# A change to a kernel

A Trainium2 kernel in raw Bass. Each change is traced through the code before it is run; then its result is given, and at the end why.

## The inputs

From the reference program:

~~~python
D_MODEL = 1024
BATCH = 1
SEQ = 1024
DEPTH = 1
HG_HEADS = 8
HG_KEY = 128
HG_VAL = D_MODEL // HG_HEADS
HG_FDIM = HG_HEADS * HG_KEY
HG_VDIM = HG_HEADS * HG_VAL
HG_CHUNK = 64
ATT_GROUPS = ((128, 1), (512, 4), (2048, 16))
N_GROUPS = 3
ATT_HEADS = 8
ATT_HEAD_DIM = 64
ATT_DIM = ATT_HEADS * ATT_HEAD_DIM
ROPE_THETA = 10000.0
N_BRANCH = 2
NORM_EPS = 1e-6
IN_SIZES = (HG_FDIM, HG_FDIM, HG_VDIM, HG_VDIM, 3 * N_GROUPS * ATT_DIM, ATT_DIM, N_BRANCH * D_MODEL)
IN_COLS = HG_FDIM * 2 + HG_VDIM * 2 + 3 * N_GROUPS * ATT_DIM + ATT_DIM + N_BRANCH * D_MODEL
IN_SPLITS = (HG_FDIM, 2 * HG_FDIM, 2 * HG_FDIM + HG_VDIM, 2 * HG_FDIM + 2 * HG_VDIM,
             2 * HG_FDIM + 2 * HG_VDIM + 3 * N_GROUPS * ATT_DIM,
             2 * HG_FDIM + 2 * HG_VDIM + 3 * N_GROUPS * ATT_DIM + ATT_DIM)
kernel_name = "hybrid_hgrn2_dilated_attn_gated_merge"
_drawn_inputs = setup_inputs
def setup_inputs(seed: int = 0) -> dict:
    key = jax.random.key(seed)
    ks = jax.random.split(key, 12)
    x = jax.random.normal(ks[0], (BATCH, SEQ, D_MODEL), jnp.float32)
    offsets = jax.random.randint(ks[1], (BATCH, 1), 0, 4096, dtype=jnp.int32)
    positions = offsets + jnp.arange(SEQ, dtype=jnp.int32)[None, :]
    norm_w = 1.0 + 0.02 * jax.random.normal(ks[2], (DEPTH, D_MODEL), jnp.float32)
    w_in = jax.random.normal(ks[3], (DEPTH, D_MODEL, IN_COLS), jnp.float32) * D_MODEL ** -0.5
    lb_logits = 0.5 * jax.random.normal(ks[4], (DEPTH + 1, HG_FDIM), jnp.float32)
    hgrn_norm_w = 1.0 + 0.02 * jax.random.normal(ks[5], (DEPTH, HG_VAL), jnp.float32)
    w_branch_a = jax.random.normal(ks[6], (DEPTH, HG_VDIM, D_MODEL), jnp.float32) * HG_VDIM ** -0.5
    w_branch_b = jax.random.normal(ks[7], (DEPTH, ATT_DIM, D_MODEL), jnp.float32) * ATT_DIM ** -0.5
    w_out = jax.random.normal(ks[8], (DEPTH, D_MODEL, D_MODEL), jnp.float32) * D_MODEL ** -0.5
    final_norm_w = 1.0 + 0.02 * jax.random.normal(ks[9], (D_MODEL,), jnp.float32)
    return {"x": x, "positions": positions, "norm_w": norm_w, "w_in": w_in, "lb_logits": lb_logits,
            "hgrn_norm_w": hgrn_norm_w, "w_branch_a": w_branch_a, "w_branch_b": w_branch_b,
            "w_out": w_out, "final_norm_w": final_norm_w}
def setup_inputs(seed=0):
    import zlib
    import numpy as np
    out = dict(_drawn_inputs(seed))
    spreads = {}
    factors = {'norm_w': 5.93, 'lb_logits': 3.166, 'hgrn_norm_w': 23.616, 'final_norm_w': 8.113}
    for name, (base, spread) in spreads.items():
        noise = np.random.default_rng([zlib.crc32(name.encode()), seed]).standard_normal(out[name].shape)
        drawn = base * np.exp(spread * noise) if base else spread * noise
        out[name] = __import__('jax').numpy.asarray(drawn.astype(out[name].dtype))
    for name, factor in factors.items():
        out[name] = (out[name] * factor).astype(out[name].dtype)
    return out
~~~

## The kernel

This version passes the check below. Parts that the changes do not touch are left out, as marked.

~~~python
import numpy as np
from contextlib import ExitStack
import concourse.bass as bass
from concourse import mybir
P = 128
D_MODEL = 1024
SEQ = 1024
KT = D_MODEL // P
HEADS = 8
NB = SEQ // P
HALF = SEQ // 2
GROUPS = 3
DILATIONS = (1, 4, 16)
PAIRS = 4
EDIM = 64
# ... lines 16 to 25 left out
def chunk_columns():
# ... lines 27 to 31 left out
    cols = []
# ... lines 33 to 51 left out
    after = np.where(s >= i, 0.0, NEG)
# ... lines 53 to 65 left out
def build(nc, d, out):
# ... lines 67 to 71 left out
    with ctx:
        sem = lambda name: ctx.enter_context(nc.semaphore(name))
        top = [0]
        def place(name, shape, dt=f32):
            n = int(np.prod(shape[1:])) * {f32: 4, f32r: 4, i32: 4, bf16: 2, u8: 1}[dt]
            t = nc.alloc_sbuf_tensor_at(name, shape, dt, offset=top[0])
            top[0] += (n + 31) // 32 * 32
            assert top[0] <= nc.sbuf_usable_end // 32 * 32, (name, top[0])
            return t
        top[0] = (nc.sbuf_base + 31) // 32 * 32
# ... lines 82 to 88 left out
        top[0] = w_hi_at
# ... lines 90 to 128 left out
        top[0] = sq_at
# ... lines 130 to 133 left out
        top[0] = late_base
# ... lines 135 to 139 left out
        x_rs = place("x_rs", [P, NB])
        level_in, mask_in = gg, vv
        pos_in, turns = sin_t, lf
        top[0] = phase_base
# ... lines 144 to 155 stand in the diff
        pt_at = top[0]
        pt = [place(f"pt{s}", [P, HALF]) for s in range(2)]
        acc = [place(f"acc{h}", [P, SEQ]) for h in range(2)]
        for name, g, h in (("k_sh", 1, 1), ("q_sh", 2, 0), ("q_sh", 2, 1), ("k_sh", 2, 0), ("k_sh", 2, 1)):
            place_side(name, g, h)
        part_at = top[0] - 4 * SEQ
        top[0] = pt_at
# ... lines 163 to 168 stand in the diff
        top[0] = phase_base
        ob_hi = place("ob_hi", [P, PAIRS, SEQ], f32r)
        ob_lo = place("ob_lo", [P, PAIRS, SEQ], f32r)
# ... lines 172 to 175 left out
        assert top[0] <= part_at
        top[0] = part_at
# ... lines 178 to 180 left out
        br_in = [cos_t, sin_t, zz[0], zz[1]]
        top[0] = phase_base
# ... lines 183 to 185 left out
        pa, pb, pc = (ctx.enter_context(nc.psum_tensor(n, [P, 2, HALF], f32)) for n in ("pa", "pb", "pc"))
# ... lines 187 to 192 left out
        const_in, lb_loaded, hg_loaded, pos_loaded, mask_loaded = (sem(n) for n in ("const_in", "lb_loaded", "hg_loaded", "pos_loaded", "mask_loaded"))
# ... lines 194 to 209 left out
        ors_done, on_done, oa_done = sem("ors_done"), sem("on_done"), sem("oa_done")
        sq_lo_done, oa_stored = sem("sq_lo_done"), sem("oa_stored")
        gate_stored = [sem(f"gate_stored{s}") for s in range(2)]
# ... lines 213 to 219 stand in the diff
        mx_made, mx_taken, mt_made, mt_taken = sem("mx_made"), sem("mx_taken"), sem("mt_made"), sem("mt_taken")
        m_stored, m_loaded, mj_done, shift_done = sem("m_stored"), sem("m_loaded"), sem("mj_done"), sem("shift_done")
        st_made, pt_done, pu_made = sem("st_made"), sem("pt_done"), sem("pu_made")
        ob_taken = sem("ob_taken")
# ... lines 224 to 237 left out
        first = lambda i: isinstance(i, int) and i == 0
        def value(eng, v):
            return v if isinstance(v, int) else eng.to_reg(v)
        UNITS = [(g, h, m) for g in range(GROUPS) for h in range(2) for m in range(4 if g < 2 else 2)]
        N_UNITS = len(UNITS)
        UNIT_SLOTS = {1: (0,), 2: (1, 2, 3), 3: (4, 5), 4: (6, 7), 5: (8, 9), 6: (10, 11), 7: (12, 13), 8: (14, 15),
                      9: (16, 17), 10: (18, 19)}
        SUM_AFTER = [1, 3, 5, 7, 9, 11, 13, 15, 16, 17, 18, 19]
        SUM_SLOTS = {3: (0,), 4: (1,), 5: (2,), 6: (3,), 7: (4,), 8: (5,), 9: (6,), 10: (7, 8), 11: (9, 10), 12: (11,)}
# ... lines 247 to 253 stand in the diff
        N_MAX = 2 * GROUPS * NB
        max_count = lambda u: 2 * u if u <= 16 else 32 + 4 * (u - 16)
        def branch_tiles(n):
            return slice(0, HEADS) if n % 2 == 0 else slice(PAIRS * (n // 2 % 2), PAIRS * (n // 2 % 2 + 1))
        def out_stage(c):
            return out_stages[c if c < 6 else c - 6][:]
        def max_bank(i, g, m):
            return pc if (g, m) == (2, 1) or (first(i) and m % 2) else pa
# ... lines 262 to 267 left out
        def max_queries(g, m):
            if g == 2:
                return [(4 * m + c, P * c, False) for c in range(4)]
            return [(c, 256 * (c % 2), c > 0 if g == 0 else c % 2 == 1) for c in (2 * m, 2 * m + 1)]
# ... lines 272 to 278 left out
        def _(sp):
# ... lines 280 to 286 left out
            for s, src in ((ident, "c_ident"), (norm_w, "norm_w")):
                sp.dma_start(s[:], d[src]).then_inc(const_in, 16)
# ... lines 289 to 299 left out
            def hgrn(i, prev, cur):
                for c in range(HG_CHUNKS):
                    if cur:
                        n = i * HG_CHUNKS + c
                        split = value(sp, n + 1)
                        sp.wait_ge(const_in, 32)
                        sp.wait_ge(w_lo_done, split)
                        sp.dma_start(w_stage[c % 2][:], d["w_in"][bass.ds(n + 2, 1)].rearrange("a p k c -> (a p) k c")).then_inc(w_loaded[c % 2], 16)
                    if prev and c == 1:
                        taken = value(sp, i * HG_CHUNKS)
                        sp.wait_ge(const_in, 32)
                        for s in range(2):
                            sp.wait_ge(z_taken[s], taken)
                        sp.dma_start(gate_d[1, bass.ds(i - 1, 1)].rearrange("a p t -> (a p) t"), gate[1][:]).then_inc(gate_stored[1], 16)
                    if prev and c == 4:
                        sp.wait_ge(const_in, 32)
                        sp.wait_ge(oa_done, i)
                        sp.dma_start(o_a_d[bass.ds(i - 1, 1)].rearrange("a p t -> (a p) t"), o_a[:]).then_inc(oa_stored, 16)
                    if cur and c == 5:
                        taken = value(sp, i * HG_CHUNKS + 5)
                        sp.wait_ge(const_in, 32)
                        for s in range(2):
                            sp.wait_ge(z_taken[s], taken)
                        sp.dma_start(gate_d[0, bass.ds(i, 1)].rearrange("a p t -> (a p) t"), gate[0][:]).then_inc(gate_stored[0], 16)
# ... lines 324 to 326 left out
            def load_stage(n, s):
# ... lines 328 to 330 left out
                        src = d["w_a"][n // 2] if n % 2 == 0 else d["w_b"][n // 2]
                    else:
                        src = d["w_out"][n - 16]
                    sp.dma_start(w_stage[s][:, 0:src.shape[1], :], src).then_inc(w_loaded[s], 16)
                else:
                    sp.dma_start(w_stage[s][:], d["w_in"][bass.ds(n, 1)].rearrange("a p k c -> (a p) k c")).then_inc(w_loaded[s], 16)
            def rows_to_queries(i):
                for g in range(GROUPS):
                    shifted = value(sp, 3 * i + g + 1)
                    sp.wait_ge(const_in, 32)
# ... lines 341 to 347 stand in the diff
                    if cur:
                        split = value(sp, n + 1)
                        sp.wait_ge(const_in, 32)
                        sp.wait_ge(w_lo_done, split)
                        load_stage(n + 2, c % 2)
                    if first(i) and c == 1:
                        for s in range(2):
                            sp.wait_ge(z_taken[s], N_HG)
                        sp.dma_start(gate_d[1, HEADS - 1], gate[1][:]).then_inc(gate_stored[1], 16)
                        sp.wait_ge(lvl_made, N_UNIT_HG * HEADS)
                    if prev and c == 0:
                        taken = value(sp, n)
                        sp.wait_ge(const_in, 32)
# ... lines 361 to 363 left out
                    if cur and c == 9:
                        if isinstance(i, int) and i == PAIRS - 1:
                            sp.wait_ge(rope_sum, 6 * PAIRS)
                            for t in range(2):
                                sp.dma_start(br_in[t][:], o_a_d[t]).then_inc(br_loaded[t], 16)
                        if first(i):
                            sp.wait_ge(oa_stored, 16 * HEADS)
                            for s in range(2):
                                sp.wait_ge(gate_stored[s], 16 * HEADS)
                        maxed = value(sp, i + 1)
                        sp.wait_ge(const_in, 32)
# ... lines 375 to 377 left out
                        sp.wait_ge(const_in, 32)
                        sp.wait_ge(m_stored, stored)
                        if prev:
                            kept = value(sp, 16 * i)
                            sp.wait_ge(const_in, 32)
                            sp.wait_ge(ob_stored, kept)
                        sp.dma_start(m_rows[:], m_d[bass.ds(i, 1)].rearrange("a (h g b) q -> (a h) g (b q)", h=2, g=GROUPS)).then_inc(m_loaded, 16)
                        rows_to_queries(i)
                    if cur and 1 <= c <= 6:
                        taken, rotated = value(sp, n), value(sp, i * 6 + c - 1)
                        sp.wait_ge(const_in, 32)
                        for s in range(2):
                            sp.wait_ge(z_taken[s], taken)
                        if c > 1:
                            sp.wait_ge(rope_sum, rotated)
                        elif prev:
                            kept = value(sp, 16 * i)
                            sp.wait_ge(const_in, 32)
                            sp.wait_ge(ag_stored, kept)
# ... lines 397 to 402 stand in the diff
                    if prev and cur and c == 7:
                        rotated = value(sp, i * 6 + 6)
                        sp.wait_ge(const_in, 32)
                        sp.wait_ge(rope_sum, rotated)
                        sp.dma_start(s_ag[:], ag_d[bass.ds(i - 1, 1)].rearrange("a p t -> (a p) t")).then_inc(ag_loaded, 16)
                    if prev and cur and c == 8:
                        done = value(sp, 2 * i)
                        sp.wait_ge(const_in, 32)
# ... lines 411 to 413 left out
            with sp.Fori(1, PAIRS - 1) as i:
                attention(i, True, True)
            attention(PAIRS - 1, True, True)
            for t in range(2, N_BR - 1):
                if t >= 4:
                    sp.wait_ge(br_lo_done, t - 3)
                if t == 2:
                    sp.wait_ge(avt_made, 3 * PAIRS)
                if t == 3:
                    sp.wait_ge(m_stored, 16 * PAIRS)
# ... lines 424 to 465 left out
        def _(pool):
            nc.gpsimd.memset(inv128[:].bitcast(f32), 1.0 / P).then_inc(init_done, 1)
            pool.wait_ge(const_in, 32)
# ... lines 469 to 479 left out
            def pad(part, what):
                pads[0] += 1
                nc.gpsimd.memset(part, what).then_inc(padded, 1)
                pool.wait_ge(padded, pads[0])
            pad(vb[:], 1.0)
            def pad_group(g):
# ... lines 486 to 492 stand in the diff
            pad_group(0)
            pool.wait_ge(oa_stored, 16 * HEADS)
            for s in range(2):
                pool.wait_ge(gate_stored[s], 16 * HEADS)
# ... lines 497 to 509 stand in the diff
                k, hf = u % KT, u // KT
                if u >= 4:
                    pe.wait_ge(h_lo_done, u - 3)
# ... lines 513 to 516 left out
            def keep_running(times):
                wide = inv128[:].rearrange("p (a c) -> p a c", a=1).to_broadcast([P, 4, P])
                for _ in range(times):
                    nc.tensor.matmul(pc[:, 0, :], inv128[:], wide, start=True, stop=True)
            pe.wait_ge(const_in, 32)
# ... lines 522 to 552 left out
            def level_product(i, j):
# ... lines 554 to 562 left out
                if j == 0:
                    for c in range(NB):
                        q_side = qq[:, P * c:P * c + P].rearrange("p (n two) -> p n two", two=2)[:, :, 1]
                        last = nc.tensor.matmul(dst[:, 64 * c:64 * c + 64], k_one[:, P * c:P * c + P], q_side, start=True, stop=True)
                else:
                    for a in range(NB // 2):
                        if j == 1:
                            k_side = k_even[:, P * a:P * a + P]
                            q_side = qq[:, 2 * P * a:2 * P * a + 2 * P].rearrange("p (n two) -> p n two", two=2)[:, :, 0]
                        else:
                            k_side, q_side = k_lv[j % 2][:, P * a:P * a + P], q_lv[j % 2][:, P * a:P * a + P]
# ... lines 574 to 619 left out
            def hgrn(i, prev, cur):
                for slot in range(2 * HG_CHUNKS):
                    if cur:
                        if not first(i) or slot >= 2:
                            project(i * HG_CHUNKS + slot // 2, slot // 2 % 2, slot % 2)
                        hgrn_cur(i, slot)
                    if prev:
                        hgrn_tail(i, slot)
            hgrn(0, False, True)
            with pe.Fori(1, HEADS) as i:
                hgrn(i, True, True)
            def maxima(i, g, m, h):
                u = 2 * (g * 4 + m) + h
# ... lines 633 to 659 stand in the diff
                if u == 0:
                    pe.wait_ge(shift_done, 3 * i)
                    pe.wait_ge(av_taken, i * 6)
                if u in (0, 8, 16):
                    pe.wait_ge(rows_in[g], i * 32)
                if u >= 2:
                    pe.wait_ge(pt_done, base + u - 1)
                pe.wait_ge(qk_lo_done, i * 4)
                pe.wait_ge(q_dupped, i * 4)
# ... lines 669 to 674 stand in the diff
                twice = lambda ap, n: ap.rearrange("p (a c) -> p a c", a=1).to_broadcast([P, n, ap.shape[1]])
                mask = twice(mask_b[:, 3 * P:4 * P], 4) if g == 2 else mask_b[:, 0:cols] if cols == 3 * P else twice(mask_b[:, 0:2 * P], 2)
                nc.tensor.matmul(bank, ident_b[:], mask, start=True, stop=False)
                for blk, at, n in units:
                    dst = pb[:, u % 2, at:at + P * n]
# ... lines 680 to 686 stand in the diff
                pe.wait_ge(pt_done, (i - 1) * N_UNITS + u + 1)
                made = (i - 1) * N_SUMS
                for blk, at, n in unit_keys(g, m):
                    for q in range(n):
                        bank = (blk + q) // 4
                        opens = (blk + q) % 4 == 0 and q == (1 if g == 0 and blk else 0)
                        closes = (blk + q) % 4 == 3 and q == 0
                        if opens:
                            k = (2 * g + h) * 2 + bank
                            if k >= 2:
                                pe.wait_ge(ob_taken, made + k - 1)
                        last = nc.tensor.matmul(pc[:, bank, P * ((blk + q) % 4):P * ((blk + q) % 4 + 1)], vb[:, g, blk, EDIM * h:EDIM * h + P],
                                                pt[u % 2][:, at + P * q:at + P * q + P], start=opens, stop=closes)
                last.then_inc(pu_made, 1)
            def attention(i, prev, cur):
                for slot in range(2 * AT_CHUNKS):
# ... lines 703 to 711 left out
                    if prev:
# ... lines 713 to 716 left out
                        if slot == 11:
                            weighted(i, N_UNITS - 1)
                    if not cur:
                        for hf in range(2):
                            if 3 <= slot < 7:
                                branch(0, 0, hf, (slot - 3,))
                            elif slot == 12:
                                branch(0, 0, hf, (4, 5, 6, 7))
                            elif slot == 13:
# ... lines 726 to 733 stand in the diff
                        pe.wait_ge(mx_taken, maxed)
                        if prev:
                            pe.wait_ge(ob_taken, summed)
                        nc.tensor.transpose(pc[0:2 * GROUPS * NB, 0, 0:P], m_all[:], ident[:]).then_inc(mt_made, 1)
# ... lines 738 to 746 left out
            def branch(j, b, hf, ks=None):
# ... lines 748 to 814 left out
        def _(act):
# ... lines 816 to 891 left out
            def hgrn_tail(i, slot):
                if slot == 2:
                    act.wait_ge(pv_made, i)
                    if not isinstance(i, int) or i > 1:
                        act.wait_ge(oa_stored, 16 * i - 16)
                    for hf in range(2):
                        t = slice(HALF * hf, HALF * (hf + 1))
                        nc.scalar.activation(sq_hi[:, t], pc[:, hf, :], ACT.Square)
                        nc.scalar.activation(o_sq[:, t], pc[:, hf, :], ACT.Square).then_inc(sq_done, 1)
# ... lines 901 to 904 left out
            def hgrn(i, prev, cur):
                for slot in range(2 * HG_CHUNKS):
# ... lines 907 to 911 left out
                    if cur:
# ... lines 913 to 917 left out
                        if c >= 4 and hf == 0 and prev:
                            act.wait_ge(gate_stored[c - 4], 16 * i)
# ... lines 920 to 926 left out
            def unit_exps(i, slot):
                for u in UNIT_SLOTS.get(slot, ()):
                    act.wait_ge(st_made, (i - 1) * N_UNITS + u + 1)
                    cols = sum(P * k for _, _, k in unit_keys(UNITS[u][0], UNITS[u][2]))
                    if u >= 2:
                        act.wait_ge(pu_made, (i - 1) * N_UNITS + u - 1)
                    nc.scalar.activation(pt[u % 2][:, 0:cols], pb[:, u % 2, 0:cols], ACT.Exp).then_inc(pt_done, 1)
            def attention(i, prev, cur):
                for slot in range(2 * AT_CHUNKS):
# ... lines 936 to 939 left out
                    if first(i):
# ... lines 941 to 946 left out
                        if slot == 10:
                            act.wait_ge(oa_stored, 16 * HEADS)
                            for s in range(2):
                                act.wait_ge(gate_stored[s], 16 * HEADS)
                        if slot == 12:
                            act.wait_ge(padded, 1)
                    if prev and hf == 0:
                        unit_exps(i, slot)
                    if cur and 4 <= slot <= 10 and hf == 0:
                        j = (slot - 4) // 2
                        act.wait_ge(rope_sum, i * 6 + j + 1)
                        if prev:
                            act.wait_ge(st_made, (i - 1) * N_UNITS + (8, 16)[j // 2])
# ... lines 960 to 965 stand in the diff
                        for b in range(2):
                            dst = vb[:, g, 4 * b:4 * b + 4, :].rearrange("p c (x e) -> p c x e", e=EDIM)[:, :, 0:3:2, :]
                            nc.scalar.activation(dst, pb[:, b, :].rearrange("p (c x e) -> p c x e", c=4, x=2), ACT.Copy).then_inc(av_taken, 1)
                    if cur:
                        if c < 6:
                            if c >= 2:
                                act.wait_ge(qk_lo_done, i * 4 + c - 1)
                            if prev and slot == 0:
                                act.wait_ge(avt_made, i * 3)
                            if prev and slot == 2:
# ... lines 976 to 978 left out
                            dst = zz[c % 2][:].rearrange("p (r i) -> p r i", r=r)[:, :, w * hf:w * (hf + 1)]
# ... lines 980 to 982 left out
                            if slot in (4, 8):
                                j = (slot - 4) // 2
                                act.wait_ge(qk_hi_done, i * 8 + 2 * j + 2)
                                for h in range(2):
                                    own, other = slice(EDIM * h, EDIM * (h + 1)), slice(EDIM * (1 - h), EDIM * (2 - h))
                                    nc.scalar.activation(q_two[j // 2][h][other, :], q_two[j // 2][h][own, :].bitcast(f32), ACT.Copy).then_inc(q_dupped, 1)
                            if slot in (6, 10):
                                j = (slot - 4) // 2
                                act.wait_ge(qk_hi_done, i * 8 + 2 * j + 2)
                                for h in range(2):
                                    rows = slice(EDIM * h, EDIM * (h + 1))
                                    nc.scalar.activation(k_sh[j // 2][h][rows, :], k_two[j // 2][h][rows, :].bitcast(f32), ACT.Copy).then_inc(k_copied, 1)
                        elif c < 9:
# ... lines 996 to 1002 stand in the diff
                            w = HALF // r
                            dst = v_t[:].rearrange("p (r i) -> p r i", r=r)[:, :, w * hf:w * (hf + 1)]
                            nc.scalar.activation(dst, z_ps[hf][:].rearrange("p (i r) -> p r i", r=r), ACT.Copy).then_inc(z_taken[hf], 1)
                        else:
                            if hf == 0:
                                act.wait_ge(rope_sum, i * 6 + 6)
                                if prev:
                                    act.wait_ge(den_ag, i)
                            take(n, hf, s_ag, ACT.Silu)
                    if first(i) and slot == 5:
                        norm_ln(HEADS)
                    if first(i) and slot == 7:
                        norm_exp(HEADS)
                    if first(i) and slot == 3:
# ... lines 1017 to 1022 stand in the diff
                        nc.scalar.activation(r_den[EDIM:P, :], acc[1][0:EDIM, :], ACT.Ln).then_inc(den_ln, 1)
                        act.wait_ge(den_ln, 2 * i)
                        nc.scalar.activation(r_den[:], r_den[:], ACT.Exp, scale=-1.0).then_inc(den_done, 1)
                    if prev and hf == 1:
# ... lines 1027 to 1032 left out
                    if cur and slot == 17:
                        act.wait_ge(mt_made, i + 1)
                        if prev:
                            act.wait_ge(m_stored, 16 * i)
                        nc.scalar.activation(m_t, pc[0:2 * GROUPS * NB, 0, 0:P], ACT.Copy, scale=-1.0).then_inc(mt_taken, 1)
            def branch_hi(t):
                if t == 0:
                    act.wait_ge(z_made[1], N_IN)
                if t == HEADS:
                    act.wait_ge(st_made, (PAIRS - 1) * N_UNITS + 16)
                if t == N_BR - 1:
                    act.wait_ge(ob_done, 2 * PAIRS)
# ... lines 1045 to 1049 left out
                nc.scalar.activation(dst, src[:], ACT.Copy).then_inc(br_hi_done, 1)
            def branch_w_hi(n):
# ... lines 1052 to 1054 left out
                nc.scalar.activation(w_hi[n % 2][:, branch_tiles(n), :], w_stage[n % 2][:, 0:kt, :], ACT.Copy).then_inc(w_hi_done, 1)
# ... lines 1056 to 1062 left out
            def split_out_hi(n):
# ... lines 1064 to 1071 left out
                nc.scalar.activation(dst[:, :, P * c:P * c + P], out_stage(c), ACT.Copy).then_inc(w_hi_done, 1)
            for j in range(KT):
# ... lines 1074 to 1083 left out
                for hf in range(2):
                    t = slice(HALF * hf, HALF * (hf + 1))
                    act.wait_ge(mg_sum, 2 * j + hf + 1)
                    nc.scalar.activation(mg_hi[:, j, t], part[:, t], ACT.Copy).then_inc(mg_hi_done, 1)
# ... lines 1088 to 1106 left out
        def _(dve):
# ... lines 1108 to 1174 left out
            def pick(i, j):
# ... lines 1176 to 1181 left out
                if 2 <= j < 4:
                    for b in range(2):
                        for g in range(64 // span):
                            low = 2 * span * g if b == 0 else P - 2 * span * g - span
                            rows = slice(low, low + span)
# ... lines 1187 to 1284 left out
            def row_max(i, g, m, h):
                u = 2 * (g * 4 + m) + h
                todo = max_queries(g, m)
                for k, (blk, at, before) in enumerate(todo):
                    lo, w = (at, 2 * P) if before else (at if g == 2 else at + P, P)
# ... lines 1290 to 1295 left out
                    if k == 0:
                        dve.wait_ge(mx_made, made)
                    if not first(i) or done >= 2:
                        dve.wait_ge(mx_taken, written)
                    nc.vector.tensor_tensor_reduce(out=peaks, in0=peaks, in1=mask, scale=1.0, scalar=NEG,
                                                       op0=ALU.add, op1=ALU.max, accum_out=m_all[:, at_m:at_m + 1]).then_inc(mx_taken, 1)
# ... lines 1302 to 1336 left out
            def attention(i, prev, cur):
                for slot in range(2 * AT_CHUNKS):
                    c, hf = slot // 2, slot % 2
                    n = N_HG + i * AT_CHUNKS + c
                    if prev:
                        for k in SUM_SLOTS.get(slot, ()):
                            g, h, b = k // 4, k // 2 % 2, k % 2
                            dve.wait_ge(pu_made, (i - 1) * N_UNITS + SUM_AFTER[k] + 1)
                            if k == 0:
                                for rows in rows_in[1:]:
                                    dve.wait_ge(rows, i * 32)
                            if g == 0:
                                nc.vector.tensor_copy(acc[h][:, HALF * b:HALF * (b + 1)], pc[:, b, :]).then_inc(ob_taken, 1)
                            else:
                                r = DILATIONS[g]
                                dst = by_residue(acc[h][:], g)[:, r // 2 * b:r // 2 * (b + 1), :]
                                dve.wait_ge(ob_taken, (i - 1) * N_SUMS + k)
                                nc.vector.tensor_tensor(dst, pc[:, b, :].rearrange("p (r i) -> p r i", r=r // 2), dst, ALU.add).then_inc(ob_taken, 1)
                    if cur:
# ... lines 1356 to 1371 stand in the diff
                    if first(i):
                        if slot != 5:
                            hgrn_tail(HEADS, slot)
                        if slot < 4:
                            rope_angles(slot)
                        if slot == 11:
                            dve.wait_ge(oa_stored, 16 * HEADS)
                            for s in range(2):
                                dve.wait_ge(gate_stored[s], 16 * HEADS)
                    if cur and slot == 19:
                        dve.wait_ge(m_loaded, 16 * i + 16)
                        r4 = m_rows[:, 1, :].rearrange("p (r i) -> p i r", r=4)
                        r16 = m_rows[:, 2, :].rearrange("p (r i) -> p i r", r=16)
                        r1 = m_rows[:, 0, :]
# ... lines 1386 to 1389 left out
                        for g in (1, 2):
                            nc.vector.tensor_copy(m_rows[:, g, :].rearrange("p (r i) -> p r i", r=DILATIONS[g]), r1.rearrange("p (i r) -> p r i", r=DILATIONS[g])).then_inc(shift_done, 1)
                    if cur and 3 <= slot <= 13 and hf == 1:
                        j = (slot - 3) // 2
                        if first(i) and j == 0:
# ... lines 1395 to 1397 left out
                        tokens = lambda t: t[:].rearrange("p (r i) -> p r i", r=r)
                        angle = lambda t: t[:].rearrange("p (i r) -> p r i", r=r)
                        nc.vector.tensor_tensor(tokens(zz[j % 2]), tokens(zz[j % 2]), angle(cos_t), ALU.mult).then_inc(rope_a, 1)
# ... lines 1401 to 1407 stand in the diff
                        g = j // 2
                        for h in range(2):
                            rounded = value(dve, i * 8 + 2 * j + h + 1)
                            dve.wait_ge(const_in, 32)
                            dve.wait_ge(qk_hi_done, rounded)
                            own, other = slice(EDIM * h, EDIM * (h + 1)), slice(EDIM * (1 - h), EDIM * (2 - h))
                            dst, hi = (q_sh[g][h][own, :], q_two[g][h]) if j % 2 == 0 else (k_two[g][h][other, :], k_two[g][h])
                            last = nc.vector.tensor_tensor(dst, zz[j % 2][own, :], hi[own, :].bitcast(f32), ALU.subtract)
                        last.then_inc(qk_lo_done, 1)
                    if first(i) and slot == 8:
# ... lines 1418 to 1426 left out
                    if prev and slot == (16 if cur else 14):
# ... lines 1428 to 1434 left out
                        for h in range(2):
                            rows = slice(EDIM * h, EDIM * (h + 1))
                            nc.vector.tensor_tensor(o_b[rows, :], acc[h][rows, :], r_den[rows, :], ALU.mult).then_inc(ob_done, 1)
            def branch_lo(t):
                dve.wait_ge(br_hi_done, t + 1)
                lo, hi = (oa_lo[:, t, :], oa_hi[:, t, :]) if t < HEADS else (ob_lo[:, t - HEADS, :], ob_hi[:, t - HEADS, :])
                src = o_b if t == N_BR - 1 else br_in[t % 4]
                nc.vector.tensor_tensor(lo, src[:], hi.bitcast(f32), ALU.subtract).then_inc(br_lo_done, 1)
            def branch_w_lo(n):
                kt, s = HEADS if n % 2 == 0 else PAIRS, n % 2
                dve.wait_ge(w_hi_done, n + 1)
                ks = branch_tiles(n)
                nc.vector.tensor_tensor(w_lo[s][:, ks, :], w_stage[s][:, 0:kt, :], w_hi[s][:, ks, :].bitcast(f32), ALU.subtract).then_inc(w_lo_done, 1)
# ... lines 1448 to 1466 left out
            def split_out_lo(n):
                c = n - N_IN - 16
                dve.wait_ge(w_hi_done, n + 1)
                hi, lo = (wq_hi, wq_lo) if c < 2 else (oa_hi, oa_lo)
                cols = slice(P * c, P * c + P)
                nc.vector.tensor_tensor(lo[:, :, cols], out_stage(c), hi[:, :, cols].bitcast(f32), ALU.subtract).then_inc(w_lo_done, 1)
# ... lines 1473 to 1554 left out
~~~

## The check

Each version is built for the chip and then run in the instruction-level simulator with its race detector on. The run must end, and the outputs must be finite and agree with the reference within bounds. A version can fail by a data race, a semaphore race, a deadlock, NaN or inf, wrong values, a read of memory that it has not written, or a refusal by the build. The simulator fills memory that was never written with NaN and refuses most reads of bytes that still belong to an earlier tile.

## Change 1, to the kernel above

~~~diff
--- before.py
+++ after.py
@@ -144,12 +144,14 @@
         q_two, q_sh, k_two, k_sh = ([[None, None] for _ in range(GROUPS)] for _ in range(4))
         sides = {"q_two": q_two, "q_sh": q_sh, "k_two": k_two, "k_sh": k_sh}
         def place_side(name, g, h):
-            sides[name][g][h] = place(f"{name}{g}{h}", [P, SEQ], f32r if g < 2 else f32)
+            sides[name][g][h] = place(f"{name}{g}{h}", [P, SEQ], f32 if (name, g) == ("k_sh", 2) else f32r)
         for name, g, h in (("q_two", 0, 0), ("q_two", 1, 0), ("q_two", 0, 1), ("q_sh", 0, 0), ("q_sh", 0, 1), ("q_two", 1, 1), ("q_sh", 1, 0),
                            ("q_sh", 1, 1), ("k_two", 0, 0), ("k_two", 0, 1), ("k_sh", 0, 0), ("k_sh", 0, 1), ("k_two", 1, 0), ("k_two", 1, 1),
                            ("k_sh", 1, 0)):
             place_side(name, g, h)
-        zz = [place(f"zz{s}", [P, SEQ]) for s in range(2)]
+        zz = [place("zz0", [P, SEQ])]
+        zz1_at = top[0]
+        zz.append(place("zz1", [P, SEQ]))
         z_swap = place("z_swap", [P, SEQ])
         vb = place("vb", [P, GROUPS, NB, 3 * EDIM])
         m_all = place("m_all", [P, 2 * GROUPS * NB])
@@ -163,6 +165,8 @@
         r_den = place("r_den", [P, SEQ])
         top[0] = pt_at
         m_rows = place("m_rows", [2, GROUPS, SEQ])
+        top[0] = zz1_at
+        k_hi2 = place("k_hi2", [P, SEQ], f32r)
         s_ag, o_b, v_t = z_swap, r_den, zz[0]
         m_t = zz[1][0:2 * GROUPS * NB, 0:P]
         oa_hi, oa_lo = h_hi, h_lo
@@ -213,7 +217,7 @@
         rope_step, sin_done = sem("rope_step"), sem("sin_done")
         swapped, rope_a, rope_b, rope_sum = sem("swapped"), sem("rope_a"), sem("rope_b"), sem("rope_sum")
         qk_hi_done, qk_lo_done, q_dupped, k_copied = sem("qk_hi_done"), sem("qk_lo_done"), sem("q_dupped"), sem("k_copied")
-        padded, row_cleared = sem("padded"), sem("row_cleared")
+        padded, q2_copied, g2_rounded = sem("padded"), sem("q2_copied"), sem("g2_rounded")
         rows_in = [sem(f"rows_in{g}") for g in range(GROUPS)]
         ag_stored, ag_loaded = sem("ag_stored"), sem("ag_loaded")
         avt_made, av_taken = sem("avt_made"), sem("av_taken")
@@ -247,7 +251,7 @@
         N_SUMS = len(SUM_AFTER)
         ROPE_STEPS = 16
         MASKS = 9
-        PADS = 19
+        PADS = 17
         N_BR = HEADS + PAIRS
         N_UNIT_HG = 2 + len(LEVELS)
         MAX_SLOTS = {8 + u: ((u // 4, u % 4),) for u in range(8)} | {16: ((2, 0), (2, 1))}
@@ -341,7 +345,7 @@
                     sp.wait_ge(shift_done, shifted)
                     for h in range(2):
                         dst = q_sh[g][h][EDIM * (1 - h):EDIM * (1 - h) + 1, :]
-                        sp.dma_start(dst.bitcast(f32) if g < 2 else dst, m_rows[h:h + 1, g, :]).then_inc(rows_in[g], 16)
+                        sp.dma_start(dst.bitcast(f32), m_rows[h:h + 1, g, :]).then_inc(rows_in[g], 16)
             def attention(i, prev, cur):
                 for c in range(AT_CHUNKS):
                     n = N_HG + i * AT_CHUNKS + c
@@ -397,6 +401,18 @@
                         for q in range(4):
                             o = q ^ 1
                             sp.dma_start(z_swap[32 * q:32 * q + 32, :], zz[(c - 1) % 2][32 * o:32 * o + 32, :]).then_inc(swapped, 16)
+                        if c == 6:
+                            if first(i):
+                                sp.wait_ge(oa_stored, 16 * HEADS)
+                                for s in range(2):
+                                    sp.wait_ge(gate_stored[s], 16 * HEADS)
+                            if prev:
+                                scored = value(sp, i * N_UNITS)
+                                sp.wait_ge(const_in, 32)
+                                sp.wait_ge(st_made, scored)
+                            for h in range(2):
+                                rows = slice(EDIM * h, EDIM * (h + 1))
+                                sp.dma_start(q_sh[2][h][rows, :].bitcast(f32), zz[0][rows, :]).then_inc(q2_copied, 16)
                     if first(i) and c == 4:
                         sp.wait_ge(oa_done, HEADS)
                         sp.dma_start(o_a_d[HEADS - 1], o_a[:]).then_inc(oa_stored, 16)
@@ -486,7 +502,8 @@
                 for h in range(2):
                     other, row = slice(EDIM * (1 - h), EDIM * (2 - h)), slice(EDIM * (1 - h), EDIM * (1 - h) + 1)
                     as_f32 = lambda ap: ap.bitcast(f32) if g < 2 else ap
-                    pad(as_f32(q_sh[g][h][other, :]), 0.0)
+                    if g < 2:
+                        pad(as_f32(q_sh[g][h][other, :]), 0.0)
                     pad(as_f32(k_sh[g][h][other, :]), 0.0)
                     pad(as_f32(k_sh[g][h][row, :]), 1.0)
             pool.wait_ge(oa_done, HEADS)
@@ -497,13 +514,6 @@
             pad_group(1)
             pad_group(2)
             assert pads[0] == PADS
-            for i in range(1, PAIRS):
-                seen, cleared = value(pool, i * N_UNITS), value(pool, i * 2 - 1)
-                pool.wait_ge(const_in, 32)
-                pool.wait_ge(st_made, seen)
-                nc.gpsimd.memset(q_sh[2][0][EDIM:EDIM + 1, :], 0.0).then_inc(row_cleared, 1)
-                pool.wait_ge(row_cleared, cleared)
-                nc.gpsimd.memset(q_sh[2][1][0:1, :], 0.0).then_inc(row_cleared, 1)
         @block.tensor
         def _(pe):
             def x_transpose(u):
@@ -633,27 +643,31 @@
                 if first(i):
                     if u >= 4:
                         pe.wait_ge(mx_taken, max_count(u - 3))
-                elif max_bank(i, g, m) is pc:
-                    pe.wait_ge(ob_taken, i * N_SUMS)
                 elif u >= 2:
                     pe.wait_ge(mx_taken, i * N_MAX + max_count(u - 1))
                 else:
                     pe.wait_ge(mx_taken, i * N_MAX)
-                if g == 2:
-                    pe.wait_ge(padded, PADS)
-                    if not first(i):
-                        pe.wait_ge(row_cleared, i * 2)
-                    pe.wait_ge(rope_sum, i * 6 + 6)
-                else:
-                    pe.wait_ge(qk_lo_done, i * 4 + 2 * g + 2)
-                    pe.wait_ge(q_dupped, i * 4 + 2 * g + h + 1)
+                pe.wait_ge(qk_lo_done, i * 4 + 2 * g + 2)
+                pe.wait_ge(q_dupped, i * 4 + 2 * g + h + 1)
                 for blk, at, before in max_queries(g, m):
                     lo = blk - 1 if before else blk
-                    at += 0 if before or g == 2 else P
-                    q_side, k_side = (q_two[g][h], k_two[g][h]) if g < 2 else (q_sh[2][h], k_sh[2][h])
-                    last = nc.tensor.matmul(max_bank(i, g, m)[:, h, at:at + P * (blk + 1 - lo)], q_side[:, P * blk:P * blk + P],
-                                            k_side[:, P * lo:P * blk + P], start=True, stop=True)
+                    at += 0 if before else P
+                    last = nc.tensor.matmul(max_bank(i, g, m)[:, h, at:at + P * (blk + 1 - lo)], q_two[g][h][:, P * blk:P * blk + P],
+                                            k_two[g][h][:, P * lo:P * blk + P], start=True, stop=True)
                 last.then_inc(mx_made, 1)
+            def maxima_of_both(i, m):
+                pe.wait_ge(g2_rounded, i * 4 + 4)
+                if max_bank(i, 2, m) is pc and not first(i):
+                    pe.wait_ge(ob_taken, i * N_SUMS)
+                else:
+                    pe.wait_ge(mx_taken, i * N_MAX + max_count(14 + 2 * m if first(i) else 16))
+                for blk, at, _ in max_queries(2, m):
+                    cols = slice(P * blk, P * blk + P)
+                    for h in range(2):
+                        rows = slice(EDIM * h, EDIM * (h + 1))
+                        last = nc.tensor.matmul(max_bank(i, 2, m)[:, h, at:at + P], q_sh[2][1 - h][rows, cols], k_hi2[rows, cols], start=True, stop=True)
+                        if blk == 4 * m + 3:
+                            last.then_inc(mx_made, 1)
             def scores_t(i, u):
                 g, h, m = UNITS[u]
                 base = (i - 1) * N_UNITS
@@ -669,6 +683,7 @@
                 pe.wait_ge(k_copied, i * 4)
                 pe.wait_ge(padded, PADS)
                 pe.wait_ge(rope_sum, i * 6)
+                pe.wait_ge(q2_copied, i * 32)
                 units = unit_keys(g, m)
                 cols = sum(P * n for _, _, n in units)
                 bank = pb[:, u % 2, 0:cols]
@@ -680,7 +695,8 @@
                     ks, qs = slice(P * blk, P * blk + P), slice(P * blk, P * (blk + n))
                     if g < 2:
                         nc.tensor.matmul(dst, k_two[g][h][:, ks], q_two[g][h][:, qs], start=False, stop=False)
-                    last = nc.tensor.matmul(dst, k_sh[g][h][:, ks], q_sh[g][h][:, qs], start=False, stop=blk == units[-1][0])
+                    q_side = q_sh[g][h][:, qs] if g < 2 else q_sh[g][h][:, qs].bitcast(f32)
+                    last = nc.tensor.matmul(dst, k_sh[g][h][:, ks], q_side, start=False, stop=blk == units[-1][0])
                 last.then_inc(st_made, 1)
             def weighted(i, u):
                 g, h, m = UNITS[u]
@@ -726,8 +742,11 @@
                                 branch(0, 1, hf, (0, 1, 2))
                     if cur:
                         for g, m in MAX_SLOTS.get(slot, ()):
-                            for h in range(2):
-                                maxima(i, g, m, h)
+                            if g == 2:
+                                maxima_of_both(i, m)
+                            else:
+                                for h in range(2):
+                                    maxima(i, g, m, h)
                     if cur and slot == 17:
                         maxed, summed = value(pe, i * N_MAX + N_MAX), value(pe, i * N_SUMS)
                         pe.wait_ge(const_in, 32)
@@ -960,6 +979,11 @@
                         for h in range(2):
                             rows = slice(EDIM * h, EDIM * (h + 1))
                             nc.scalar.activation((q_two, k_two)[j % 2][j // 2][h][rows, :], zz[j % 2][rows, :], ACT.Copy).then_inc(qk_hi_done, 1)
+                    if cur and slot == 14:
+                        act.wait_ge(q2_copied, i * 32 + 32)
+                        for h in range(2):
+                            rows = slice(EDIM * h, EDIM * (h + 1))
+                            nc.scalar.activation(q_sh[2][1 - h][rows, :], q_sh[2][h][rows, :].bitcast(f32), ACT.Copy).then_inc(g2_rounded, 1)
                     if cur and slot in (15, 17, 19):
                         g = (slot - 15) // 2
                         act.wait_ge(avt_made, i * 3 + g + 1)
@@ -996,7 +1020,7 @@
                             g = c - 6
                             act.wait_ge(z_made[hf], n + 1)
                             if g == 0 and hf == 0:
-                                act.wait_ge(rope_sum, i * 6 + 5)
+                                act.wait_ge(q2_copied, i * 32 + 32)
                             elif hf == 0:
                                 act.wait_ge(avt_made, i * 3 + g)
                             r = DILATIONS[g]
@@ -1017,6 +1041,11 @@
                         act.wait_ge(rope_step, ROPE_STEPS)
                         nc.scalar.activation(cos_t[:], cos_t[:], ACT.Sin).then_inc(sin_done, 1)
                         nc.scalar.activation(sin_t[:], sin_t[:], ACT.Sin).then_inc(sin_done, 1)
+                    if cur and slot == 14:
+                        act.wait_ge(rope_sum, i * 6 + 6)
+                        for h in range(2):
+                            rows = slice(EDIM * h, EDIM * (h + 1))
+                            nc.scalar.activation(k_hi2[rows, :], k_sh[2][h][rows, :], ACT.Copy).then_inc(g2_rounded, 1)
                     if prev and slot == (14 if cur else 13):
                         act.wait_ge(ob_taken, i * N_SUMS)
                         nc.scalar.activation(r_den[0:EDIM, :], acc[0][EDIM:P, :], ACT.Ln).then_inc(den_ln, 1)
@@ -1356,16 +1385,14 @@
                         for g, m in MAX_SLOTS.get(slot - 1, ()):
                             for h in range(2):
                                 row_max(i, g, m, h)
-                    if cur and slot in (12, 14):
-                        j = (slot - 4) // 2
-                        dve.wait_ge(rope_a, i * 6 + j + 1)
-                        dve.wait_ge(rope_b, i * 6 + j + 1)
+                    if cur and slot == 14:
+                        dve.wait_ge(rope_a, i * 6 + 6)
+                        dve.wait_ge(rope_b, i * 6 + 6)
                         if prev:
                             dve.wait_ge(st_made, i * N_UNITS)
                         for h in range(2):
                             rows = slice(EDIM * h, EDIM * (h + 1))
-                            dst = (q_sh, k_sh)[j % 2][2][h]
-                            last = nc.vector.tensor_tensor(dst[rows, :], zz[j % 2][rows, :], z_swap[rows, :], ALU.add)
+                            last = nc.vector.tensor_tensor(k_sh[2][h][rows, :], zz[1][rows, :], z_swap[rows, :], ALU.add)
                         last.then_inc(rope_sum, 1)
                     if cur and hf == 0:
                         split_lo(n + 1, (c + 1) % 2)
@@ -1401,7 +1428,7 @@
                         nc.vector.tensor_tensor(tokens(z_swap), tokens(z_swap), angle(sin_t), ALU.mult).then_inc(rope_b, 1)
                         dve.wait_ge(rope_a, i * 6 + j + 1)
                         dve.wait_ge(rope_b, i * 6 + j + 1)
-                        if j < 4:
+                        if j < 5:
                             nc.vector.tensor_tensor(zz[j % 2][:], zz[j % 2][:], z_swap[:], ALU.add).then_inc(rope_sum, 1)
                     if cur and 4 <= slot <= 10 and hf == 0:
                         j = (slot - 4) // 2
~~~

### Trace

1. Hunks in order.
- `place_side`: `q_sh[2]` becomes f32r, `k_sh[2]` stays f32; bytes are unchanged.
- `zz1_at` records the address of `zz[1]`; `k_hi2` (f32r, 4 KiB per partition) is laid over it.
- Semaphores: `row_cleared` goes; `q2_copied` and `g2_rounded` arrive. `PADS` 19 to 17.
- `rows_to_queries`: bitcast for every group.
- SP, c == 6: two DMAs from `zz[0]` to own rows of `q_sh[2][h]`.
- Pool: no `q_sh[2]` pads, no row-clearing loop.
- PE: `maxima` keeps groups 0 and 1; `maxima_of_both` does group 2 with 64-row operands; `scores_t` waits `q2_copied` and bitcasts `q_sh[2]`.
- ACT slot 14: rounds q into the opposite tile's other half and k into `k_hi2`; slot 12's `v_t` wait changes.
- DVE: the j = 4 sum is in place at slot 11; only j = 5 remains at slot 14.

2. Placement and types. Does `k_hi2` move anything? `top[0]` had been reset to `pt_at` for `m_rows`, and is reset to `phase_base` after it; all other addresses are kept. Scores of group 2 use `k_sh` f32 and `q_sh[...].bitcast(f32)`: matching types. The maxima use `q_sh[2][1-h]` and `k_hi2`, both f32r, and both written by ACT as f32r. ACT may read and write SBUF. Closed.

3. Pads. `vb` 1, groups 0 and 1 six each, group 2 two heads times two: 1 + 12 + 4 = 17, equal to `PADS`.

4. SP DMA of q. `rotated` at c = 6 is i*6 + 5; j = 4 (slot 11) now adds into `zz[0]` because `j < 5`, and gives the fifth `rope_sum`. So the source is finished: 5 for i = 0, 11 for i = 1, 23 for i = 3. The four swap DMAs go out before the new waits, so DVE slot 13 is not held by them.
Is the destination free? At i = 0 the three phase-one waits `oa_stored` and both `gate_stored` at 128 stand; the `oa_stored` DMA is issued at c == 4 and the last `gate_stored` one at c == 1, before SP blocks. For i ≥ 1, `st_made` at i*20 means every old scores matmul has completed.
Each DMA adds 16; the total after trip i is 32*(i+1). Both waits ask for the full total, so sharing the semaphore between the pair is harmless. The next pair is issued after later `z_taken` values that ACT posts after its own waits, and PE's scores have also passed by then.

5. Does the c == 6 wait make a cycle? SP needs scores unit 19 of the previous trip. `unit_exps` shows units 18 and 19 at ACT slot 10, ahead of ACT's `q2_copied` wait at slot 12. `scores_t` needs pt values only through u - 1; its other trip counts, the rows at u = 0, 8 and 16 among them, are reached in the former trip. Weights for the chunks up to slot 11 were issued by SP at c ≤ 3. The removed code already stalled DVE slot 12 on the same `st_made`, and ACT slot 12 on the result, so no back edge appears in the printed lines. The exact PE slots of `scores_t` are left out.

6. `v_t` is `zz[0]`. ACT slot 12 now waits `q2_copied` at i*32 + 32, so the DMA's reads have landed, and the DMA itself followed `rope_sum` i*6 + 5. The overwrite is ordered after both DVE's add and the copy.

7. ACT slot 14, q. Writing `q_sh[2][1-h][rows]` from `q_sh[2][h][rows]` keeps partitions 0:64 or 64:128. The wait `q2_copied` implies old scores are done and phase-one data saved. Do scores then add unwanted products? In `k_sh[2][1-h]` those rows are zero except one row of 1.0, and the matching query row is overwritten by `rows_to_queries`; finite q times 0 gives 0. Is that row overwritten before maxima read it? The DMA waits `shift_done`, which follows `mx_taken` for all maxima. The former clearing served a 128-row max product; the new product reads just the other head's 64 rows, rewritten by ACT each trip. So dropping `row_cleared` loses nothing.

8. ACT slot 14, k. `rope_sum` i*6 + 6 comes from DVE's last read of `zz[1]`; the swap DMAs from `zz[1]` preceded it by the `swapped` data path. So `k_hi2` may overwrite those bytes. Next writer there is `m_t` at slot 17, after `mt_made`, hence after all maxima. The next trip's `zz[1]` is written by ACT after that; the tail's `br_in[3]` load waits `m_stored`. PE waits `g2_rounded` at i*4 + 4, four increments per trip from ACT: 4, 8, 16 at i = 0, 1, 3. DVE slot 14 itself comes before its `split_lo`, and needs PE slot 13, which precedes any `g2_rounded` wait; no loop.

9. PSUM in `maxima_of_both`. m = 0 uses `pa`, m = 1 `pc`; head h writes bank h. The two heads are different row tiles (rows 0 and 64); the Trainium skill's PSUM page forbids different row tiles in one bank at once, but here head 0 is always bank 0 and head 1 bank 1. Previous users: at i = 0, `pa` was last used by units 12 and 13, and the wait is `max_count(14)` = 28; `pc` by units 14 and 15, wait 32. At i = 2, `pa` waits 96 + 32 = 128, past unit 15; `pc` waits `ob_taken` 2*N_SUMS, after the weighted sums. Could a 64-row matmul run beside an earlier 128-row one in the same bank? Those were read by DVE first, so they had completed.

10. `mx_made`. At blk = 3 and blk = 7 each head increments once: counts 17, 18, 19, 20, the old per-unit order. The TensorE page states that matmuls complete in program order, so head 0's increment covers all four of its blocks; head 1 may still be writing, in the other bank. `row_max` column offsets P*c match `at`. Its exact `made` expression is left out.

11. Removed waits. `padded` in the maxima guarded `k_sh` pads, no longer read there; scores still wait 17. `rope_sum` is reached through `g2_rounded`. `scores_t` needs the rounded rows finite and finished: PE itself waited `g2_rounded` earlier. i = 4 in the tail asks `q2_copied` 128 = 4*32, reachable.

12. Values. The group-2 maximum is now a product of rounded operands. It feeds only a shift shared by all groups of a query, which cancels between numerator and denominator; scores themselves remain f32. A small shift error cannot overflow Exp.

13. DVE slot 11 for j = 4: in-place add, no `st_made` needed since only `zz[0]` and `z_swap` are touched. The c == 6 swap into `z_swap` waits `rope_sum` i*6 + 5. Good.

14. Weighing. No printed line leaves an open race or count. The riskiest new access is `k_hi2` on `zz[1]`, closed by `act.wait_ge(rope_sum, i * 6 + 6)` before and `act.wait_ge(mt_made, i + 1)` after; next is the two-row-tile maxima, closed by separate banks. The remaining doubt is in unseen lines and the builder's view of mixed f32 and f32r rows. The forecast is a pass.

Verdict before the run: it passes the check (chance of passing: 83 in 100).

### Result

The version failed with a data race.

~~~text
RaceCondition: Single-core race (core 0)
WRITE(q_sh00_113) without proper synchronization with prior op WRITE(q_sh00_113) which is Pool instruction #16, but this WRITE is only synchronized with Pool instructions through #15. The current op is SDMA packets on HWDGE queue of SP (qSPDynamicHW) engines 0,1,2,3,4,5,6,7,8,9,10,11,12,13,14,15 (#129 on engine 0).
Prior Instruction I-885 :  PL Memset wait:S[oa_done]>=8 out=[dt.float32@q_sh00_113_set+65536:[[1024, 64], [1, 1024]]] mode=Const constant=0  update:S[padded]++1
Current Instruction I-384 :  SP DMACopy wait:S[shift_done]>=1 out=[dt.float32@q_sh00_113_set+65536:[[1024, 1], [64, 16], [1, 64]]] in=[dt.float32@m_rows_140_set:[[3072, 1], [64, 16], [1, 64]]] queue=qSPDynamicHW mode=Copy oob_is_err=True cce_op=AluOpType.bypass single_packet=False ant_dge_precooked=False  update:S[rows_in0]+=16
~~~

## Trying a fix

The prior write is Pool's `pad` memset of partitions 64 to 127 of `q_sh[0][0]`, gated by `oa_done` >= 8 and posting `padded`. The current one is SP's DMA in `rows_to_queries` into partition 64, gated by `shift_done` >= 1. Before the change, group 2 of `maxima` waited `padded` at `PADS`; its `mx_made` let DVE reach `mx_taken`, then the maxima went through `m_t` and `m_rows` to `shift_done`. `maxima_of_both` drops that wait, and SP has none for `padded`. Step 11 counted only the `k_sh` pads as guarded; the scores' wait comes a trip later. A late memset could erase the shift row. All six `q_sh` pads of groups 0 and 1 share the gap. The repair must put all 17 pads before every row DMA. An SP wait would do; PE's restores the proven chain.

~~~diff
--- before.py
+++ after.py
@@ -657,4 +657,5 @@
                 last.then_inc(mx_made, 1)
             def maxima_of_both(i, m):
+                pe.wait_ge(padded, PADS)
                 pe.wait_ge(g2_rounded, i * 4 + 4)
                 if max_bank(i, 2, m) is pc and not first(i):
~~~

PE now sees all 17 pads before group 2's `mx_made`, so `shift_done` carries them to each row DMA. Pool's pads need `oa_done`, `oa_stored` and `gate_stored` only, none of which follows these maxima, so no cycle arises. The total stays 17 and never rises later. The run had reached trip 0's row DMA; the later trips, with `k_hi2` over `zz[1]` and the reused `q_sh[2]`, and the values are untested and are the main remaining risk. Chance of passing: 84 in 100.

The patched version passed the check.

The run confirms that restoring `pe.wait_ge(padded, PADS)` cures the race; nothing was run on a chip. "All six `q_sh` pads" is wrong: there are four. Nor must all 17 pads precede the row DMAs: the last `q_sh` pad is the eleventh. The pads do not need "`oa_done`, `oa_stored` and `gate_stored` only": Pool also waits `const_in` and `padded`, and some of its lines before the pads are left out, so the absence of a cycle rests on the run. The group-2 maxima again wait for pads they do not read; a wait on SP would spare PE that.

## Why change 1 failed

The rule is that a wait orders the instructions whose increments it counted before everything that later follows from the waiting engine, not just before its next instruction. It comes from the code and the message. The Trainium skill (architecture page) says engines are ordered only by semaphores, so a chip could be harmed as well: a late memset would zero the shift row.

The trace in hindsight. Step 11 went wrong: "`padded` in the maxima guarded `k_sh` pads, no longer read there; scores still wait 17." It assumed that a wait protects only the operands of the instruction behind it.

The printed code showed otherwise: `pad_group` clears the whole `other` half of `q_sh[0]` and `q_sh[1]`, and `rows_to_queries` writes one row of that half. Following `shift_done` backwards through the printed lines of trip 0 meets no `padded` wait above 1.

Step 3 counted the pads without asking who writes the same bytes next. Step 7 looked at the row DMAs, but only against the scores and maxima of group 2. Step 14's "No printed line leaves an open race or count" is false for the same reason. The counts rechecked stand: 17 pads, `max_count(14)` = 28, 128 at trip 2, and `mx_made` 17 to 20. The patched version passed with those counts unchanged.

To carry over. When a change removes a wait, even one whose own instruction no longer reads the guarded bytes, trace the semaphore chain downstream on every engine, and check each later read or write of bytes the awaited engine wrote, and each later write to bytes it read, especially in the first trip.
